# A change to a kernel

A Trainium2 kernel in Tile. Each change is traced through the code before it is run; then its result is given, and at the end why.

## The inputs

From the reference program:

~~~python
D_MODEL = 2048
BATCH = 1
SEQ = 128
DEPTH = 1
DEC_BATCH = 1
DEC_SEQ = 512
PAST_LEN = 256
GRID_W = 64
N_HEADS_A = 8
HEAD_K = 128
HEAD_V = 128
WIDTH_A = N_HEADS_A * HEAD_V
N_GROUPS_B = 8
GROUP_C = 128
WIDTH_B = N_GROUPS_B * GROUP_C
MIX_WIDTH = WIDTH_A + WIDTH_B
SGU_CHUNK = 128
DELTA_CHUNK = 64
SHORT_CONV = 5
FFN_CONV = 3
D_FF = 5632
N_MOD = 6
EPS = 1e-6
QK_WIDTH = N_HEADS_A * HEAD_K
QKV_WIDTH = 2 * QK_WIDTH + WIDTH_A
IN_OFFSETS = (QKV_WIDTH, QKV_WIDTH + WIDTH_A, QKV_WIDTH + WIDTH_A + 2 * N_HEADS_A,
              QKV_WIDTH + WIDTH_A + 4 * N_HEADS_A, QKV_WIDTH + WIDTH_A + 4 * N_HEADS_A + WIDTH_B)
P_IN = QKV_WIDTH + WIDTH_A + 4 * N_HEADS_A + 2 * WIDTH_B
kernel_name = "hybrid_gdn_gmlp_flow_step"
_first_inputs = setup_inputs
_narrow_inputs = setup_inputs
~~~

The reference program's inputs, by name, type and shape:

~~~text
x_prompt: float32 [1, 128, 2048]
x_sample: float32 [1, 512, 2048]
state_fwd: float32 [1, 1, 8, 128, 128]
state_bwd: float32 [1, 1, 8, 128, 128]
c: float32 [1, 2048]
c_ctx: float32 [2048]
w_ada: float32 [1, 2048, 12288]
b_ada: float32 [1, 12288]
norm1_w: float32 [1, 2048]
w_in: float32 [1, 2048, 6176]
conv_a_w: float32 [1, 1, 5, 3072]
a_log: float32 [1, 2, 8]
dt_bias: float32 [1, 2, 8]
gdn_norm_w: float32 [1, 128]
sgu_norm_w: float32 [1, 1024]
sgu_w: float32 [1, 8, 128, 128]
sgu_b: float32 [1, 8, 128]
w_out: float32 [1, 2048, 2048]
norm2_w: float32 [1, 2048]
w_up: float32 [1, 2048, 11264]
ffn_conv_w: float32 [1, 3, 3, 11264]
ffn_conv_b: float32 [1, 11264]
w_down: float32 [1, 5632, 2048]
final_norm_w: float32 [2048]
~~~

## The kernel

This version passes the check below. Parts that the changes do not touch are left out, as marked.

~~~python
from contextlib import ExitStack
import concourse.bass as bass
import concourse.tile as tile
from concourse import mybir
from concourse._compat import with_exitstack
F32 = mybir.dt.float32
F32R = mybir.dt.float32r
AF = mybir.ActivationFunctionType
ALU = mybir.AluOpType
PSUM = bass.MemoryType.PSUM
DRAM = bass.MemoryType.DRAM
D = 2048
KD = 16
TL, TC = 512, 128
T = TL + TC
HALF = 320
H = 8
NF = 44
EPS = 1e-6
CTX_OFF = 516
CONV_LEN = 644
ROWS, GW = 8, 64
LOG = False
class Light:
    def __init__(self, gen, deps=(), lat=0.0):
        self.gen, self.deps, self.lat = gen, deps, lat
        self.ready, self.done = None, None
class Weave:
    def __init__(self):
        self.t = 0.0
        self.lights = []
    def add(self, gen, deps=(), lat=0.0):
        x = Light(gen, deps, lat)
        self.lights.append(x)
        return x
    def _ready(self, x):
        if x.ready is None:
            if any(d.done is None for d in x.deps):
                return None
            x.ready = max([self.t if not x.deps else 0.0] + [d.done for d in x.deps]) + x.lat
        return x.ready
    def _advance(self, x):
        try:
            pe, lat = next(x.gen)
            self.t += pe
            x.ready = self.t + lat
        except StopIteration:
            x.done = self.t
            self.lights.remove(x)
    def poll(self):
        again = True
        while again:
            again = False
            for x in self.lights:
                r = self._ready(x)
                if r is not None and r <= self.t:
                    self._advance(x)
                    again = True
                    break
    def heavy(self, cost):
        self.t += cost
        self.poll()
    def finish(self, *xs):
        t0 = self.t
        while any(x.done is None for x in xs):
            rs = [(self._ready(x), n) for n, x in enumerate(self.lights)]
            r, n = min((r, n) for r, n in rs if r is not None)
            self.t = max(self.t, r)
            self._advance(self.lights[n])
        if LOG and self.t > t0 + 0.5:
            print(f"forced: {t0:.1f} -> {self.t:.1f}")
class Mark:
    def __init__(self, done=None):
        self.done = done
@with_exitstack
def hybrid_step_kernel(ctx: ExitStack, tc: tile.TileContext, i, o):
    nc = tc.nc
    V, S, G, PE, SY = nc.vector, nc.scalar, nc.gpsimd, nc.tensor, nc.sync
    ctx.enter_context(tc.manual_schedule())
    const = ctx.enter_context(tc.tile_pool(name="const", bufs=1))
    actp = ctx.enter_context(tc.tile_pool(name="act", bufs=16))
    wp = ctx.enter_context(tc.tile_pool(name="w", bufs=3))
    dram = ctx.enter_context(tc.tile_pool(name="dram", bufs=1, space=DRAM))
    psA = ctx.enter_context(tc.tile_pool(name="psA", bufs=2, space=PSUM))
    ps1 = ExitStack()
    psG = ps1.enter_context(tc.tile_pool(name="psG", bufs=3, space=PSUM))
    psB = ps1.enter_context(tc.tile_pool(name="psB", bufs=1, space=PSUM))
    wv = Weave()
    def gbank():
        return psG.tile([128, 512], F32, tag="g", name="g")
    def cload(name, shape):
        t = const.tile(shape, F32, name=name)
        SY.dma_start(out=t, in_=i[name])
        return t
    reqs = []
    def want(src, n):
        reqs.append((src, n))
    KP = 512
    for e in range(8):
        want(i["w_sv0"][e], KP)
        if e >= 4:
            want(i["w_h"][e - 4, 0], KP)
    for j in range(4):
        want(i["w_h"][j, 1], KP)
    for m in range(4, 32):
        for hf in range(2):
            want(i["w_h"][m, hf], KP)
    for ci in range(2):
        for pc in range(8):
            want(i["w_sv12"][ci, pc], 272)
    for nm, n in (("w_u", 8), ("w_out", KD)):
        for m in range(n):
            for hf in range(2):
                want(i[nm][m, hf], KP)
    for g in range(NF // 4):
        for n in range(4):
            for m in (2 * (4 * g + n), 2 * (4 * g + n) + 1):
                for hf in range(2):
                    want(i["w_up"][m, hf], KP)
            if n == 0 and g:
                for dp in range(8):
                    want(i["w_down"][g - 1, dp], KP)
    for dp in range(8):
        want(i["w_down"][NF // 4 - 1, dp], KP)
    raws, pieces = {}, {}
    nxt = {"raw": 0, "conv": 0, "use": 0}
    def load_to(r):
        while nxt["raw"] <= min(r, len(reqs) - 1):
            src, n = reqs[nxt["raw"]]
            raw = wp.tile([128, 1024], F32, tag="wraw", name="wraw")
            SY.dma_start(out=raw[:, :2 * n], in_=src)
            raws[nxt["raw"]] = raw
            nxt["raw"] += 1
    def conv_to(p):
        while nxt["conv"] <= min(p, 2 * len(reqs) - 1):
# ... lines 136 to 139 left out
            hi = wp.tile([128, KP], F32R, tag="whi", name="whi", bufs=4)
            lo = wp.tile([128, KP], F32R, tag="wlo", name="wlo", bufs=4)
# ... lines 142 to 147 left out
    def piece():
        p = nxt["use"]
        nxt["use"] += 1
        conv_to(p + 2)
        load_to(p // 2 + 2)
        return pieces.pop(p)
    def new_act(k):
        return (actp.tile([128, T + 2], F32R, tag="ahi", name=f"ahi{k}"),
                actp.tile([128, T + 2], F32R, tag="alo", name=f"alo{k}"))
    def split(src, k):
        hi, lo = new_act(k)
        S.activation(out=hi[:, :T], in_=src, func=AF.Copy)
        V.tensor_tensor(out=lo[:, :T], in0=src, in1=hi[:, :T].bitcast(F32), op=ALU.subtract)
        return hi, lo
    def mm3(outs, wh, wl, xs, first, last, ext=0):
        for n, (a, b) in enumerate(((wl, xs[0]), (wh, xs[1]), (wh, xs[0]))):
            for hh in range(2):
                c = slice(hh * HALF, (hh + 1) * HALF + hh * ext)
                PE.matmul(out=outs[hh], lhsT=a, rhs=b[:, c], start=first and n == 0, stop=last and n == 2)
    def kprod(outs, acts, k0, k1, first, last, ext=0):
        for k in range(k0, k1):
            if k % 4 == 0:
                hi, lo = piece()
            c = slice(k % 4 * 128, (k % 4 + 1) * 128)
            mm3(outs, hi[:, c], lo[:, c], acts[k], first and k == k0, last and k == k1 - 1, ext)
            yield 0.82
    def pa_tile():
        pt = psA.tile([128, 2, 512], F32, tag="pA", name="pA")
        return pt, [pt[:, 0, :HALF], pt[:, 1, :HALF]]
    def proj(acts, k0=0, k1=KD, after=None):
        pt, outs = pa_tile()
        for k, c in enumerate(kprod(outs, acts, k0, k1, True, True), k0):
            wv.heavy(c)
            if after is not None:
                after(k)
        return pt
    c_pad = cload("c_pad", [128, KD, 32])
    S.activation(out=c_pad, in_=c_pad, func=AF.Silu)
    mods = const.tile([128, 6, KD, 2], F32, name="mods")
    scm = const.tile([128, 2, KD, 2], F32, name="scm")
    CH = [[(0, 2 * e), (0, 2 * e + 1), (1, 2 * e), (1, 2 * e + 1)] for e in range(8)]
# ... lines 189 to 193 left out
    cs = {}
    def ada_load_to(p, pool, last):
        while acur["n"] <= min(p, last):
            n = acur["n"]
            w = pool.tile([128, 2, 512], F32, tag="wada", name="wada")
            SY.dma_start(out=w, in_=i["w_ada"][n // 8, n % 8].rearrange("p (a b) -> p a b", a=2))
            aw[n] = w
            acur["n"] += 1
    def ada_piece(pa, ch, pc):
        w = aw.pop(ch * 8 + pc)
        for a in range(2):
            k = pc * 2 + a
            r = 32 * (k % 4)
            PE.matmul(out=pa[r:r + 32, :], lhsT=c_pad[:, k, :], rhs=w[:, a, :],
                      start=k < 4, stop=k >= 12, skip_group_check=True)
    def ada_finish(pa, ch, pool):
        asb = pool.tile([128, 512], F32, tag="asb", name="asb")
        S.activation(out=asb, in_=pa, func=AF.Copy)
        def rest():
# ... lines 213 to 216 left out
            am = pool.tile([128, 4, 2], F32, tag="am", name="am")
# ... lines 218 to 233 left out
    def ada_light(ch0, ch1, pool, spool, gap):
        for ch in range(ch0, ch1):
            pa = psB.tile([128, 512], F32, tag="pa", name="pa")
            for pc in range(8):
                ada_load_to(ch * 8 + pc + 1, pool, ch1 * 8 - 1)
                ada_piece(pa, ch, pc)
                yield 0.43, gap
            rest = ada_finish(pa, ch, spool)
            yield 0.0, 1.5
            rest()
            yield 0.43, gap
    def bcast_row(cols, get):
        a, b = get(), get()
        for c in range(5):
            PE.matmul(out=a[:, c * 128:(c + 1) * 128] if c < 4 else b[:, :128],
                      lhsT=cols[:, c:c + 1].to_broadcast([128, 128]), rhs=cs["ident"],
                      start=True, stop=True)
        return a, b
    def col_sums(acc, get):
        ps = get()
        for c in range(5):
            PE.matmul(out=ps[:, c:c + 1], lhsT=acc[:, c * 128:(c + 1) * 128], rhs=cs["ones"][:, 0:1],
                      start=True, stop=True)
        return ps
    def rsqrt5(ps, scale, eps, pool):
        r = pool.tile([128, 5], F32, tag="rs", name="rs")
        V.tensor_scalar(out=r, in0=ps[:, 0:5], scalar1=scale, scalar2=eps, op0=ALU.mult, op1=ALU.add)
        r2 = pool.tile([128, 5], F32, tag="rs2", name="rs2")
        G.tensor_tensor(out=r2, in0=r, in1=cs["mhalf"][:, 0:5], op=ALU.pow)
        return r2
    def sumsq(acc, src, first, pool, tag="sq"):
        if first:
            S.activation(out=acc, in_=src, func=AF.Square)
        else:
            sq = pool.tile([128, T], F32, tag=tag, name="sq")
            S.activation(out=sq, in_=src, func=AF.Square)
            V.tensor_tensor(out=acc, in0=acc, in1=sq, op=ALU.add)
    svss = const.tile([128, 5, 3], F32, name="svss")
    def sv_outs(n, get):
        a0, _ = pa_tile()
        a1, _ = pa_tile()
        g = get()
        return [a0[:, 0, :n], a0[:, 1, :n], a1[:, 0, :n], a1[:, 1, :n], g[:, :n]]
    def sv_k(outs, k, acts, wts, n):
        hi, lo = wts
        for t in range(5):
            tk = slice(t * 128, (t + 1) * 128)
            xh, xl = acts[k][0][:, tk], acts[k][1][:, tk]
            PE.matmul(out=outs[t], lhsT=xh, rhs=lo, start=k == 0, stop=False)
            PE.matmul(out=outs[t], lhsT=xh, rhs=hi, start=False, stop=False)
            PE.matmul(out=outs[t], lhsT=xl, rhs=hi, start=False, stop=k == KD - 1)
            yield 3 * n / 2400.0
    def sv_finish(outs, ci, col0, n, skip, get):
        for t in range(5):
            g = get()[:, :n]
            S.activation(out=g, in_=outs[t][:, skip:skip + n], func=AF.Gelu_apprx_tanh)
            G.dma_start(out=svd[:, t, col0:col0 + n], in_=g)
            S.activation(out=outs[t][:, skip:skip + n], in_=g, func=AF.Square, accum_out=svss[:, t, ci:ci + 1])
    mixd = dram.tile([KD, 128, T], F32, name="mixd")
    svd = dram.tile([128, 5, 1024], F32, name="svd")
    gcd = dram.tile([80, 128], F32, name="gcd")
    pard = dram.tile([4, 128, 2, HALF], F32, name="pard")
    lbd = dram.tile([2, 128, 160], F32, name="lbd")
    abr = const.tile([128, 5, 32], F32, name="abr")
    hs = []
    with tc.tile_pool(name="start", bufs=1) as sp, tc.tile_pool(name="start2", bufs=2) as sp2, \
            tc.tile_pool(name="start7", bufs=6) as sp7:
        xs, xq = [], []
        for q in range(4):
            t = sp.tile([128, 4, T], F32, name=f"xq{q}")
            SY.dma_start(out=t, in_=i["xT"][:, q * 4:(q + 1) * 4, :])
            xq.append(t)
        cs["ident"] = cload("ident", [128, 128])
        ada_load_to(4, sp7, 63)
        for nm, sh in (("b_ada", [128, 6, KD]), ("n1w", [128, KD])):
            cs[nm] = cload(nm, sh)
        load_to(0)
        for nm, v, n in (("ones", 1.0, 128), ("half", 0.5, 8), ("mhalf", -0.5, 8)):
            cs[nm] = const.tile([128, n], F32, name=nm)
            V.memset(cs[nm], v)
        for nm, sh in (("dmask", [128, 2, 128]), ("n2w", [128, KD]), ("a_log", [128, 16]),
                       ("dt_bias", [128, 16]), ("i16", [128, 16]), ("rmask", [128, 2]), ("lv", [128, 32]),
                       ("nl32", [128, 32]), ("i32", [128, 32]), ("conv_a", [128, 24, 5]),
                       ("gdn_w", [128, 1]), ("sgu_nw", [128, 8])):
            cs[nm] = cload(nm, sh)
        acc = sp.tile([128, T], F32, name="acc")
        for q in range(4):
            for a in range(4):
                xs.append(xq[q][:, a, :])
                sumsq(acc, xq[q][:, a, :], q + a == 0, sp2)
        pa0 = psB.tile([128, 512], F32, tag="pa", name="pa")
        for pc in range(2):
            ada_load_to(pc + 4, sp7, 63)
            ada_piece(pa0, 0, pc)
        r2 = rsqrt5(col_sums(acc, gbank), 1.0 / D, EPS, sp)
        bc = bcast_row(r2, gbank)
        bcs = sp.tile([128, T], F32, name="bcs")
        V.tensor_copy(out=bcs[:, :TL], in_=bc[0])
        V.tensor_copy(out=bcs[:, TL:], in_=bc[1][:, :TC])
        for k in range(2):
            V.tensor_tensor(out=xs[k], in0=xs[k], in1=bcs, op=ALU.mult)
        def modulate_k(k):
            x = xs[k]
            if k > 1:
                V.tensor_tensor(out=x, in0=x, in1=bcs, op=ALU.mult)
            for seg, r in ((slice(0, TL), 0), (slice(TL, T), 1)):
                V.tensor_scalar(out=x[:, seg], in0=x[:, seg], scalar1=scm[:, 0, k, r:r + 1],
                                scalar2=mods[:, 0, k, r:r + 1], op0=ALU.mult, op1=ALU.add)
            hs.append(split(x, k))
        pend = []
        outs = None
        def half_tile(j):
            pt, po = pa_half()
            for _ in kprod(po, hs, 0, 8, True, True):
                yield
            par = wp.tile([128, 1024], F32, tag="wraw", name="par")[:, 0:T].rearrange("p (a b) -> p a b", a=2)
            for hh in range(2):
                S.activation(out=par[:, hh, :], in_=pt[hh][:, :HALF], func=AF.Copy)
            G.dma_start(out=pard[j], in_=par)
        def pa_half():
            pt = [gbank(), gbank()]
            return pt, [p[:, :HALF] for p in pt]
        gq = []
        def g0():
            gq.append(0)
            return xq[3].rearrange("p a b -> p (a b)")[:, 480 * len(gq) - 480:480 * len(gq)]
        def sv_stage(e):
            for a in range(2):
                wts = piece()
                for _ in sv_k(outs, 2 * e + a, hs, wts, KP):
                    yield
            if e == 7:
                for t in range(5):
                    V.tensor_copy(out=abr[:, t, :], in_=outs[t][:, 0:32])
                sv_finish(outs, 0, 0, 480, 32, g0)
            if e >= 4:
                yield from half_tile(e - 4)
        def work(n):
            for _ in range(n):
                while pend:
                    if next(pend[0], 1) is None:
                        break
                    pend.pop(0)
        for e in range(8):
            pa = psB.tile([128, 512], F32, tag="pa", name="pa") if e else pa0
            for pc in range(8):
                if e or pc > 1:
                    ada_load_to(e * 8 + pc + 4, sp7, 63)
                    ada_piece(pa, e, pc)
                if pc == 3 and e:
                    if outs is None:
                        outs = sv_outs(KP, gbank)
                    pend.append(sv_stage(e - 1))
                work(3)
            rest = ada_finish(pa, e, sp2)
# ... lines 389 to 397 left out
    for nm in ("gc", "neg", "es", "egl", "beta"):
        gate[nm] = const.tile([128, 5, 2, H], F32, name=nm)
    dmask = cs["dmask"]
    def gates(gp):
        tri = hp.tile([128, 10, 128], F32, tag="DT", name="tri")[:, 0:4, :]
        G.dma_start(out=tri, in_=i["tri"])
        alog, dtb = cs["a_log"], cs["dt_bias"]
        yield 0.0, 0.0
        a = gp.tile([128, 5, 16], F32, name="a")
        V.tensor_tensor(out=a, in0=abr[:, :, 0:16], in1=dtb.unsqueeze(1).to_broadcast([128, 5, 16]),
                        op=ALU.add)
        e = gp.tile([128, 5, 16], F32, name="e")
        S.activation(out=e, in_=a, func=AF.Abs)
        S.activation(out=e, in_=e, func=AF.Exp, scale=-1.0)
        z = gp.tile([128, 5, 16], F32, name="z")
        V.tensor_scalar(out=z, in0=e, scalar1=2.0, scalar2=None, op0=ALU.add)
        V.reciprocal(out=z, in_=z)
        V.tensor_tensor(out=z, in0=z, in1=e, op=ALU.mult)
        z2 = gp.tile([128, 5, 16], F32, name="z2")
        V.tensor_tensor(out=z2, in0=z, in1=z, op=ALU.mult)
        p = gp.tile([128, 5, 16], F32, name="p")
        V.tensor_scalar(out=p, in0=z2, scalar1=1.0 / 17, scalar2=None, op0=ALU.mult)
        for n in (15, 13, 11, 9, 7, 5, 3):
            V.scalar_tensor_tensor(out=p, in0=p, scalar=1.0 / n, in1=z2, op0=ALU.add, op1=ALU.mult)
        V.scalar_tensor_tensor(out=p, in0=p, scalar=1.0, in1=z, op0=ALU.add, op1=ALU.mult)
        V.tensor_scalar(out=a, in0=a, scalar1=0.0, scalar2=None, op0=ALU.max)
        V.scalar_tensor_tensor(out=a, in0=p, scalar=2.0, in1=a, op0=ALU.mult, op1=ALU.add)
        S.activation(out=alog, in_=alog, func=AF.Exp)
        gl = gp.tile([128, 5, 2, H], F32, name="gl")
        V.scalar_tensor_tensor(out=gl.rearrange("p c d h -> p c (d h)"), in0=a, scalar=-1.0,
                               in1=alog.unsqueeze(1).to_broadcast([128, 5, 16]),
                               op0=ALU.mult, op1=ALU.mult)
        b = gate["beta"].rearrange("p c d h -> p c (d h)")
        S.activation(out=b, in_=abr[:, :, 16:32], func=AF.Exp, scale=-1.0)
        V.tensor_scalar(out=b, in0=b, scalar1=1.0, scalar2=None, op0=ALU.add)
        V.reciprocal(out=b, in_=b)
# ... lines 434 to 440 left out
        V.tensor_copy(out=gate["gc"], in_=pv[0])
        ghc = gp.tile([128, H, 5, 2], F32, name="ghc")
        for d in range(2):
            V.tensor_copy(out=ghc[:, :, :, d], in_=gate["gc"][:, :, d, :].rearrange("p c h -> p h c"))
        S.activation(out=gate["neg"], in_=pv[0], func=AF.Exp)
        V.tensor_scalar(out=gate["neg"], in0=gate["neg"], scalar1=-1.0, scalar2=None, op0=ALU.mult)
        S.activation(out=gate["es"], in_=pv[1], func=AF.Exp)
        S.activation(out=gate["egl"], in_=pv[2], func=AF.Exp)
        yield 1.1, 2.5
        pt = gbank()
        PE.transpose(out=pt[:80, :128], in_=ghc.rearrange("p h c d -> p (h c d)"), identity=cs["ident"])
        gr = hp.tile([128, 128], F32, tag="sqk", name="gr")[:80, :]
        V.tensor_copy(out=gr, in_=pt[:80, :128])
        G.dma_start(out=gcd, in_=gr)
        yield 0.1, 0.0
    hd = ExitStack()
    hp = hd.enter_context(tc.tile_pool(name="hd", bufs=1))
    hp2 = hd.enter_context(tc.tile_pool(name="hd2", bufs=2))
    i16, rmask, lv, nl32, i32 = (cs[n] for n in ("i16", "rmask", "lv", "nl32", "i32"))
    cw, gw, snw = cs["conv_a"], cs["gdn_w"], cs["sgu_nw"]
    pads = []
    for n in range(2):
        pd = hp.tile([128, 648], F32, name=f"pad{n}")
        G.memset(pd, 0.0)
        pads.append(pd)
    UF = hp.tile([128, 10, 128], F32, name="UF")
    G.memset(UF, 0.0)
    T64 = hp.tile([128, 5, 64], F32, name="T64")
    G.memset(T64, 0.0)
    npad = [0]
    def off(c):
        return c * 128 if c < 4 else CTX_OFF
    def blk(b):
        return slice(32 * b, 32 * b + 32)
    pairs = (((0, 1), (2, 3)), ((1, 0), (3, 2)))
    halves = (slice(0, 64), slice(64, 128))
    segs = ((slice(2, 2 + HALF), 0, slice(0, HALF)), (slice(2 + HALF, 2 + TL), 1, slice(0, TL - HALF)),
            (slice(6 + TL, 6 + T), 1, slice(TL - HALF, HALF)))
    def conv(pt, idx, dst, part=None):
        pd = pads[npad[0] % 2]
        npad[0] += 1
        for a, hh, b in segs:
            if part is None:
                S.activation(out=pd[:, a], in_=pt[:, hh, b], func=AF.Copy)
            else:
                V.tensor_tensor(out=pd[:, a], in0=pt[:, hh, b], in1=part[:, hh, b], op=ALU.add)
        yield 0.0, 1.0
        V.tensor_scalar(out=dst, in0=pd[:, 0:CONV_LEN], scalar1=cw[:, idx, 0:1], scalar2=None, op0=ALU.mult)
        for tp in range(1, 5):
            V.scalar_tensor_tensor(out=dst, in0=pd[:, tp:tp + CONV_LEN], scalar=cw[:, idx, tp:tp + 1],
                                   in1=dst, op0=ALU.mult, op1=ALU.add)
            yield 0.0, 0.8
        S.activation(out=dst, in_=dst, func=AF.Silu)
    dload = {}
    def delta_load(h):
        S0 = hp.tile([128, 2, 128], F32, tag="S0", name="S0")
        G.dma_start(out=S0, in_=i["states"][:, h].rearrange("d p e -> p d e"))
        R = hp.tile([128, 10, 128], F32, tag="R", name="R")
        G.dma_start(out=R, in_=gcd[10 * h:10 * h + 10, :].rearrange("u t -> (u t)").unsqueeze(0)
                    .to_broadcast([128, 1280]).rearrange("p (u t) -> p u t", u=10))
        dload[h] = (S0, R)
    def delta(h, KQ, Vt, sg, vfree, tails):
# ... lines 503 to 505 left out
        Kt = hp.tile([128, 5, 128], F32, tag="Kt", name="Kt")
        Vn = hp.tile([128, 5, 128], F32, tag="Vn", name="Vn")
        pk, pc = gbank(), gbank()
# ... lines 509 to 511 left out
        V.tensor_copy(out=Kt[:, 0:4, :], in_=pk.rearrange("p (c t) -> p c t", c=4))
        V.tensor_copy(out=Kt[:, 4, :], in_=pc[:, 0:128])
# ... lines 514 to 517 left out
        vfree.done = wv.t
        ssk = hp.tile([128, 5], F32, tag="ssk", name="ssk")
        sqk = hp.tile([128, 128], F32, tag="sqk", name="sqk")
        for c in range(5):
            S.activation(out=sqk, in_=Kt[:, c, :], func=AF.Square, accum_out=ssk[:, c:c + 1])
        DT = hp.tile([128, 10, 128], F32, tag="DT", name="DT")
# ... lines 524 to 528 left out
        S.activation(out=DT, in_=DT, func=AF.Exp)
        S.activation(out=R[:, 0:8, :], in_=R[:, 0:8, :], func=AF.Exp)
        V.tensor_scalar(out=ssk, in0=ssk, scalar1=EPS, scalar2=None, op0=ALU.add)
        nk = hp.tile([128, 5], F32, tag="nk", name="nk")
        G.tensor_tensor(out=nk, in0=ssk, in1=cs["half"][:, 0:5], op=ALU.pow)
        rk = hp.tile([128, 5], F32, tag="rk", name="rk")
        V.reciprocal(out=rk, in_=ssk)
        rb = hp.tile([128, 5, 2], F32, tag="rb", name="rb")
        V.tensor_tensor(out=rb, in0=beh, in1=rk.unsqueeze(2).to_broadcast([128, 5, 2]), op=ALU.mult)
        rbs = hp.tile([128, 5, 2], F32, tag="rbs", name="rbs")
        V.tensor_tensor(out=rbs, in0=rb, in1=esh, op=ALU.mult)
# ... lines 540 to 542 left out
        LT = hp.tile([128, 10, 128], F32, tag="LT", name="LT")
# ... lines 544 to 559 left out
        Ls = hp.tile([128, 10, 32], F32, tag="s1", name="Ls")
# ... lines 561 to 563 left out
        V.tensor_tensor(out=Ls, in0=Ls, in1=i32.unsqueeze(1).to_broadcast([128, 10, 32]), op=ALU.add)
        Ll = hp.tile([128, 10, 32], F32, tag="s3", name="Ll")
        V.transpose(out=Ll[:, 0::2, :], in_=Ls[:, 0::2, :])
        S.activation(out=Ll[:, 1::2, :], in_=Ls[:, 1::2, :], func=AF.Copy)
# ... lines 568 to 570 left out
        S.activation(out=KQ[:, 1, :], in_=KQ[:, 1, :], func=AF.Square)
        Lr = hp.tile([128, 10, 32], F32, tag="s2", name="Lr")
        V.transpose(out=Lr, in_=Ll)
# ... lines 574 to 577 left out
        scan = hp.tile([128, 20, 128], F32, tag="scan", name="scan")
# ... lines 579 to 584 left out
        W16 = hp.tile([128, 10, 16], F32, tag="W16", name="W16")
        tm = hp.tile([128, 10, 16], F32, tag="tm", name="tm")
        V.tensor_copy(out=W16, in_=i16.unsqueeze(1).to_broadcast([128, 10, 16]))
# ... lines 588 to 592 left out
        W = hp.tile([128, 10, 32], F32, tag="W", name="W")
        V.tensor_scalar(out=W[:, :, 0:16], in0=W16, scalar1=rmask[:, 0:1], scalar2=None, op0=ALU.mult)
        V.tensor_scalar(out=W[:, :, 16:32], in0=W16, scalar1=rmask[:, 1:2], scalar2=None, op0=ALU.mult)
        X = hp.tile([128, 10, 32], F32, tag="X", name="X")
        V.transpose(out=X, in_=W)
        yield 0.0, 1.0
        def quads(a, b):
            ps = gbank()
            p3 = ps[:, 0:320].rearrange("p (u t) -> p u t", u=10)
            for u in range(10):
                for q in range(4):
                    PE.matmul(out=p3[blk(q), u, :], lhsT=a[blk(q), u, :], rhs=b[blk(q), u, :],
                              start=True, stop=True)
            return p3
        p3 = quads(Lr, X)
        P = hp.tile([128, 10, 32], F32, tag="s1", name="P")
        V.tensor_tensor(out=P, in0=p3, in1=lv.unsqueeze(1).to_broadcast([128, 10, 32]), op=ALU.mult)
        yield 1.5, 0.9
        p3 = quads(W, P)
        Tt = hp.tile([128, 10, 32], F32, tag="s2", name="Tt")
        Uu = hp.tile([128, 10, 32], F32, tag="s3", name="Uu")
        V.tensor_tensor(out=Tt[:, 0::2, :], in0=X[:, 0::2, :], in1=p3[:, 0::2, :], op=ALU.add)
        V.tensor_tensor(out=Uu[:, 1::2, :], in0=X[:, 1::2, :], in1=p3[:, 1::2, :], op=ALU.add)
        V.transpose(out=Tt[:, 1::2, :], in_=Uu[:, 1::2, :])
        V.transpose(out=Uu[:, 0::2, :], in_=Tt[:, 0::2, :])
# ... lines 618 to 625 left out
        Q = hp.tile([128, 5, 32], F32, tag="Q", name="Q")
        V.tensor_copy(out=Q, in_=p3)
# ... lines 628 to 658 left out
        Q6 = hp.tile([128, 5, 64], F32, tag="Q6", name="Q6")
        V.tensor_copy(out=Q6, in_=p3)
# ... lines 661 to 667 left out
        S.mul(out=UF[halves[0], 0::2, halves[1]], in_=p3[halves[0]], mul=-1.0)
        V.tensor_scalar(out=UF[halves[1], 1::2, halves[0]], in0=p3[halves[1]], scalar1=-1.0,
                        scalar2=None, op0=ALU.mult)
        yield 1.1, 0.5
        nst = hp.tile([128, 2, 128], F32, tag="nst", name="nst")
        sts = {0: S0[:, 0, :], 7: S0[:, 1, :]}
        for s in range(5):
            cd = [(s, 0), (3 - s, 1)] if s < 4 else [(4, 0), (4, 1)]
            pss, rr, vds = [], [], []
            for c, d in cd:
                ps = gbank()
                pss.append(ps)
                if s < 4:
                    PE.matmul(out=ps[:, 0:128], lhsT=KQ[:, 0, off(c):off(c) + 128], rhs=sts[2 * c + d],
                              start=True, stop=True)
                    r = hp.tile([128, 128], F32, tag=f"r{d}", name="r")
# ... lines 684 to 690 left out
            for n, (c, d) in enumerate(cd):
                PE.matmul(out=pss[n][:, 128:256], lhsT=UF[:, 2 * c + d, :], rhs=rr[n], start=True, stop=True)
                if s != 3:
                    vd = hp.tile([128, 128], F32, tag=f"vd{d}", name="vd")
# ... lines 695 to 702 left out
            for n, (c, d) in enumerate(cd):
                PE.matmul(out=pss[n][:, 256:384], lhsT=Kt[:, c, :], rhs=vds[n], start=True, stop=True)
                if s < 4:
                    u2 = 2 * (c + 1 if d == 0 else c - 1) + d
                    sts[u2] = scan[:, u2, :]
                    V.scalar_tensor_tensor(out=sts[u2], in0=sts[2 * c + d], scalar=eglh[:, c, d:d + 1],
                                           in1=pss[n][:, 256:384], op0=ALU.mult, op1=ALU.add)
                else:
                    V.tensor_copy(out=nst[:, d, :], in_=pss[n][:, 256:384])
            yield 0.43, 0.6
        G.dma_start(out=o["states"][:, h].rearrange("d p e -> p d e"), in_=nst)
        po, pc = gbank(), gbank()
        for c in range(5):
            oo = po[:, c * 128:(c + 1) * 128] if c < 4 else pc[:, 0:128]
            mms = [(scan[:, 8 + 2 * c + d, :], DT[:, 2 * c + d, :]) for d in range(2)]
            if c < 4:
                mms += [(sts[2 * c + d], R[:, 2 * c + d, :]) for d in range(2)]
            for n, (a, b) in enumerate(mms):
                PE.matmul(out=oo, lhsT=a, rhs=b, start=n == 0, stop=n == len(mms) - 1)
        if h + 1 < H:
            delta_load(h + 1)
        tails.append(wv.add(delta_tail(h, KQ, sg, scan, po, pc), lat=0.3))
        yield 3.9, 0.0
    def delta_tail(h, KQ, sg, scan, po, pc):
        y = scan[:, 0:5, :].rearrange("p a b -> p (a b)")
        for seg, pp in ((slice(0, TL), po), (slice(TL, T), pc[:, 0:TC])):
            S.activation(out=y[:, seg], in_=pp, func=AF.Square)
            V.scalar_tensor_tensor(out=sg[:, seg], in0=pp, scalar=gw, in1=sg[:, seg],
                                   op0=ALU.mult, op1=ALU.mult)
        for seg, o0 in ((slice(0, TL), 0), (slice(TL, T), CTX_OFF)):
            V.scalar_tensor_tensor(out=y[:, seg], in0=KQ[:, 1, o0:o0 + seg.stop - seg.start],
                                   scalar=128.0 * 128.0 * EPS, in1=y[:, seg], op0=ALU.mult, op1=ALU.add)
        yield 0.0, 2.6
        ps = col_sums(y, gbank)
        f = rsqrt5(ps, 1.0 / 128, 128.0 * EPS * EPS, hp)
        yield 1.1, 2.6
        b0, b1 = bcast_row(f, gbank)
        V.tensor_tensor(out=sg[:, :TL], in0=sg[:, :TL], in1=b0, op=ALU.mult)
        V.tensor_tensor(out=sg[:, TL:], in0=sg[:, TL:], in1=b1[:, :TC], op=ALU.mult)
        G.dma_start(out=mixd[h], in_=sg)
        yield 1.1, 0.0
    gpool = hd.enter_context(tc.tile_pool(name="gates", bufs=1))
    lg = wv.add(gates(gpool), [Mark(0.0)], 4.0)
    wv.poll()
    deltas, vfree, tails = [], [], []
    for h in range(H):
        if h > 1:
            wv.finish(deltas[h - 2])
            wv.finish(tails[h - 2])
        KQ = hp2.tile([128, 2, CONV_LEN], F32, tag="KQ", name="KQ")
        Vt = hp.tile([128, CONV_LEN], F32, tag="V", name="V")
        sg = hp2.tile([128, T], F32, tag="sg", name="sg")
        cl = []
        for j, dst in enumerate((KQ[:, 1, :], KQ[:, 0, :], Vt, None)):
            part = None
            if h == 0:
                part = hp.tile([128, 10, 128], F32, tag="LT", name="part").rearrange("p a b -> p (a b)")
                part = part[:, 0:T].rearrange("p (a b) -> p a b", a=2)
                G.dma_start(out=part, in_=pard[j])
            pt = proj(hs, 0 if h else 8)
            if h == 0 and j == 0:
                la = wv.add(ada_light(8, 20, hp2, hp, 5.6))
            if j < 3:
                cl.append(wv.add(conv(pt, 3 * h + j, dst, part), cl[-1:] + (vfree[-1:] if j == 2 else [])))
                wv.poll()
            else:
                src = pt[:, :, :HALF]
                if part is not None:
                    V.tensor_tensor(out=part, in0=src, in1=part, op=ALU.add)
                    src = part
                S.activation(out=sg.rearrange("p (a b) -> p a b", a=2), in_=src, func=AF.Silu)
        deps = cl + [lg] + deltas[-1:]
        vfree.append(Mark())
        if h == 0:
            wv.finish(lg)
            delta_load(0)
        deltas.append(wv.add(delta(h, KQ, Vt, sg, vfree[-1], tails), deps, 0.0))
        if LOG:
            print(f"head {h} projected at {wv.t:.1f}", [d.done and round(d.done) for d in deltas])
    def g1():
        return hp2.tile([128, 272], F32, tag="svt", name="svt")
    for ci in (1, 2):
        outs = sv_outs(272, gbank)
        for k in range(KD):
            wts = piece()
            for c in sv_k(outs, k, hs, wts, 272):
                wv.heavy(c)
        sv_finish(outs, ci, 480 + 272 * (ci - 1), 272, 0, g1)
    rsv = hp.tile([128, 5], F32, name="rsv")
    def sv_norm():
        yield 0.0, 3.0
        rs = hp.tile([128, 5], F32, name="rs_sv")
        V.tensor_reduce(out=rs, in_=svss, axis=mybir.AxisListType.X, op=ALU.add)
        V.tensor_scalar(out=rs, in0=rs, scalar1=1.0 / 1024, scalar2=EPS, op0=ALU.mult, op1=ALU.add)
        G.tensor_tensor(out=rsv, in0=rs, in1=cs["mhalf"][:, 0:5], op=ALU.pow)
        yield 0.0, 1.5
    ln = wv.add(sv_norm())
    def sgu(g, pt):
        ug = hp2.tile([128, T], F32, tag="sg", name="ug")
        S.activation(out=ug.rearrange("p (a b) -> p a b", a=2), in_=pt[:, :, :HALF], func=AF.Gelu_apprx_tanh)
        sv = hp.tile([128, CONV_LEN], F32, tag="V", name="sv")[:, 0:T].rearrange("p (t c) -> p t c", t=5)
        SY.dma_start(out=sv, in_=svd[:, :, g * 128:(g + 1) * 128])
        wb = hp2.tile([128, 2, 128], F32, tag="sgwb", name="sgwb")
        SY.dma_start(out=wb, in_=i["sgu_wb"][:, g])
        yield 0.0, 4.0
        V.tensor_tensor(out=sv, in0=sv, in1=rsv.unsqueeze(2).to_broadcast([128, 5, 128]), op=ALU.mult)
# ... lines 809 to 823 left out
    def mix_load():
        for pool, tag, n in ((hp2, "KQ", 2), (hp2, "KQ", 2), (hp, "scan", 4), (hp, "LT", 2), (hp, "DT", 2),
                             (hp, "R", 2), (hp, "Kt", 1), (hp, "Vn", 1)):
            if tag == "KQ":
                t = pool.tile([128, 2, CONV_LEN], F32, tag=tag, name="mixh")[:, :, 0:T]
            else:
                t = pool.tile([128, 5 * n, 128], F32, tag=tag, name="mixh")
                t = t.rearrange("p (a b) c -> p a (b c)", a=n)
            holds.extend(t[:, a, :] for a in range(n))
        for k in range(8):
            (SY if k < 6 else G).dma_start(out=holds[k], in_=mixd[k])
        yield 0.0, 0.0
    ms = []
    def mix_split(k):
        if k < 14:
            ms.append(split(holds[k], k))
# ... lines 840 to 848 left out
    def mix_last(k):
        if k == 14:
            wv.finish(sgs[7])
            ms.append(split(holds[15], 15))
    pt0 = proj(ms, after=mix_last)
    hd.close()
    x1p = ctx.enter_context(tc.tile_pool(name="x1", bufs=1))
    fp = ctx.enter_context(tc.tile_pool(name="ff", bufs=1))
    fp2 = ctx.enter_context(tc.tile_pool(name="ff2", bufs=2))
    x1, h2 = [], []
    fcw = fp.tile([128, 2 * NF, 9], F32, name="fcw")
    SY.dma_start(out=fcw, in_=i["ffn_w"])
    fcb = fp.tile([128, 2 * NF], F32, name="fcb")
    SY.dma_start(out=fcb, in_=i["ffn_b"])
    NP = (ROWS + 2) * (GW + 2)
    fpads = []
    for n in range(2):
        pd = fp.tile([128, NP + TC + 2], F32, name=f"fpad{n}")
        G.memset(pd, 0.0)
        fpads.append(pd)
    def residual(pt, k, m):
        x = x1[k]
        for seg, hh, b, r in ((slice(0, HALF), 0, slice(0, HALF), 0),
                              (slice(HALF, TL), 1, slice(0, TL - HALF), 0),
                              (slice(TL, T), 1, slice(TL - HALF, HALF), 1)):
            V.scalar_tensor_tensor(out=x[:, seg], in0=pt[:, hh, b], scalar=mods[:, m, k, r:r + 1],
                                   in1=x[:, seg], op0=ALU.mult, op1=ALU.add)
    def h2_split(k):
        hi, lo = new_act(k)
        for seg, r in ((slice(0, TL), 0), (slice(TL, T), 1)):
            sc = scm[:, 1, k, r:r + 1]
            S.activation(out=hi[:, seg], in_=x1[k][:, seg], func=AF.Copy, scale=sc)
            V.scalar_tensor_tensor(out=lo[:, seg], in0=x1[k][:, seg], scalar=sc,
                                   in1=hi[:, seg].bitcast(F32), op0=ALU.mult, op1=ALU.subtract)
        V.tensor_copy(out=hi[:, T:], in_=mods[:, 3, k, :])
        V.tensor_tensor(out=lo[:, T:], in0=mods[:, 3, k, :], in1=hi[:, T:].bitcast(F32), op=ALU.subtract)
        h2.append((hi, lo))
    with tc.tile_pool(name="ada2", bufs=2) as ap2, tc.tile_pool(name="ada1", bufs=1) as ap1:
        la = wv.add(ada_light(20, 24, ap2, ap1, 4.4))
        acc = fp.tile([128, T], F32, tag="bcs", name="acc")
        for k in range(KD):
            x = x1p.tile([128, T], F32, name=f"x1_{k}")
# ... lines 891 to 904 left out
    def norm2():
        yield 0.0, 10.0
        r2 = rsqrt5(col_sums(acc, gbank), 1.0 / D, EPS, fp)
        yield 0.6, 2.6
        bc = bcast_row(r2, gbank)
        bcs = fp.tile([128, T], F32, tag="bcs", name="bcs")
        S.activation(out=bcs[:, :TL], in_=bc[0], func=AF.Copy)
        S.activation(out=bcs[:, TL:], in_=bc[1][:, :TC], func=AF.Copy)
        bcss.append(bcs)
        yield 1.1, 0.0
    ln2 = wv.add(norm2())
    with tc.tile_pool(name="gg", bufs=5) as ggp:
        def up(m, tag):
            pt, _ = pa_tile()
            for c in kprod([pt[:, 0, :HALF], pt[:, 1, :HALF + 2]], h2, 0, KD, True, True, 2):
                wv.heavy(c)
            acc = fp2.tile([128, T], F32, tag=tag, name=tag)
            return acc, wv.add(upconv(m, pt, acc), [ln2])
        def upconv(m, pt, acc):
# ... lines 924 to 927 left out
            wsh = fp2.tile([128, 2], F32, tag="wsh", name="wsh")
# ... lines 929 to 958 left out
        def gate_mul(gt, vl, hi, lo):
            S.activation(out=gt, in_=gt, func=AF.Silu)
            yield 0.0, 0.8
            V.tensor_tensor(out=vl, in0=gt, in1=vl, op=ALU.mult)
            S.activation(out=hi, in_=vl, func=AF.Copy)
            yield 0.0, 0.8
            V.tensor_tensor(out=lo, in0=vl, in1=hi.bitcast(F32), op=ALU.subtract)
        def gated(n):
            gt, l1 = up(2 * n, "gt")
            vl, l2 = up(2 * n + 1, "vl")
            hi = ggp.tile([128, T], F32R, tag="ghi", name="ghi")
            lo = ggp.tile([128, T], F32R, tag="glo", name="glo")
            return (hi, lo), wv.add(gate_mul(gt, vl, hi, lo), [l1, l2], 0.0)
        def down(g, gs, ls):
            def part(d, q0, q1):
                (hi, lo), pt = ws[d], pts[d]
                for q in range(q0, q1):
                    c = slice(q * 128, (q + 1) * 128)
                    mm3([pt[:, 0, :HALF], pt[:, 1, :HALF]], hi[:, c], lo[:, c], gs[q], q == 0, q == 3)
                    wv.heavy(0.82)
            ws, pts = {}, {}
            early = 2 if g == NF // 4 - 1 else 0
            wv.finish(*ls[:3])
            for d in range(KD):
                if d not in ws:
                    for e in range(d, max(d + 1, early)):
                        ws[e] = piece()
                        pts[e] = psD.tile([128, 2, 512], F32, tag="d", name="d")
                        part(e, 0, 3)
                    wv.finish(*ls)
                part(d, 3, 4)
                pt = pts[d]
                residual(pt, d, 5)
                if g == NF // 4 - 1:
                    sumsq(facc, x1[d], d == 0, fp2, "vl")
                    S.activation(out=x1[d], in_=x1[d], func=AF.Copy, scale=fnw[:, d:d + 1])
        prev = None
        for g in range(NF // 4):
            cur = []
            for n in range(4):
                cur.append(gated(4 * g + n))
                if g == 0 and n == 0:
                    wv.finish(ln2)
                    ps1.close()
                    psD = ctx.enter_context(tc.tile_pool(name="psD", bufs=2, space=PSUM))
                if n == 0 and prev is not None:
                    down(g - 1, [x[0] for x in prev], [x[1] for x in prev])
            prev = cur
        wv.finish(*[x[1] for x in prev[:3]])
        facc = fp.tile([128, T], F32, tag="bcs", name="facc")
        fnw = fp.tile([128, KD], F32, name="fnw")
        SY.dma_start(out=fnw, in_=i["fnw"])
        down(NF // 4 - 1, [x[0] for x in prev], [x[1] for x in prev])
        pt, _ = pa_tile()
        r2 = rsqrt5(col_sums(facc, lambda: pt[:, 0, :]), 1.0 / D, EPS, fp)
        pt, _ = pa_tile()
        bc = bcast_row(r2, iter([pt[:, 0, :], pt[:, 1, :]]).__next__)
        bcs = fp.tile([128, T], F32, tag="bcs", name="rf")
        S.activation(out=bcs[:, :TL], in_=bc[0], func=AF.Copy)
        V.tensor_copy(out=bcs[:, TL:], in_=bc[1][:, :TC])
        for k in range(KD):
            (G if k % 3 == 1 else V).tensor_tensor(out=x1[k], in0=x1[k], in1=bcs, op=ALU.mult)
            SY.dma_start(out=o["y"][:, k, :], in_=x1[k])
OUTS = {"y": (128, KD, T), "states": (2, H, 128, 128)}
def layout(**x):
    import numpy as np
    x = {k: np.asarray(v) for k, v in x.items()}
    f = np.float32
    A = {}
    xx = np.concatenate([x["x_sample"][0], x["x_prompt"][0]], axis=0)
    A["xT"] = xx.T.reshape(KD, 128, T).transpose(1, 0, 2)
    cp = np.zeros((D, 32), f)
    cp[:, 0] = x["c"][0]
# ... lines 1032 to 1044 left out
    def tiles(w):
        n = w.shape[1] // 128
        return w.reshape(2, 8, 128, n, 128).transpose(3, 0, 2, 1, 4).reshape(n, 2, 128, 1024)
    A["w_h"] = tiles(w[:, :4096]).reshape(4, 8, 2, 128, 1024).transpose(1, 0, 2, 3, 4).reshape(32, 2, 128, 1024)
    A["w_u"] = tiles(w[:, 4128:5152])
    def rows(w):
        return w.reshape(8, 2, 128, w.shape[1]).transpose(0, 2, 1, 3).reshape(8, 128, -1)
# ... lines 1052 to 1063 left out
    u = tiles(x["w_up"][0])
    A["w_up"] = u.reshape(2, NF, 2, 128, 1024).transpose(1, 0, 2, 3, 4).reshape(2 * NF, 2, 128, 1024)
    A["w_down"] = x["w_down"][0].reshape(11, 4, 128, 8, 2, 128).transpose(0, 3, 2, 4, 1, 5).reshape(11, 8, 128, 1024)
    A["ffn_w"] = x["ffn_conv_w"][0].reshape(9, 2, NF, 128).transpose(3, 2, 1, 0).reshape(128, 2 * NF, 9)
    A["ffn_b"] = x["ffn_conv_b"][0].reshape(2, NF, 128).transpose(2, 1, 0).reshape(128, 2 * NF)
    n = np.arange(128)
    A["ident"] = np.eye(128)
    s = np.zeros((128, 2))
    for g in range(4):
        s[32 * g, 0] = s[32 * g + 1, 1] = 1
    A["sel"] = s
    j, t = n[:, None], n[None, :]
    A["tri"] = np.stack([j <= t, j >= t, j > t, j < t], axis=1)
    A["dmask"] = np.stack([np.where(j <= t, 0.0, -1e30), np.where(j >= t, 0.0, -1e30)], axis=1)
    A["i16"] = (n[:, None] % 16 == np.arange(16)[None, :])
    r = n % 32
    A["rmask"] = np.stack([r < 16, r >= 16], axis=1)
    A["i32"] = r[:, None] == np.arange(32)[None, :]
    A["nl32"] = A["i32"] - 1.0
    A["lv"] = (r[:, None] >= 16) & (np.arange(32)[None, :] < 16)
    return {k: np.ascontiguousarray(v, dtype=f) for k, v in A.items()}
def kernel(**inputs):
    import numpy as np
    import concourse.bacc as bacc
    from concourse.bass_utils import run_bass_kernel_spmd
    arrays = layout(**inputs)
    nc = bacc.Bacc("TRN2", target_bir_lowering=False, num_devices=1)
    ins = {k: nc.dram_tensor(f"in_{k}", v.shape, F32, kind="ExternalInput").ap() for k, v in arrays.items()}
    outs = {k: nc.dram_tensor(f"out_{k}", s, F32, kind="ExternalOutput").ap() for k, s in OUTS.items()}
    with tile.TileContext(nc) as tc:
        hybrid_step_kernel(tc, ins, outs)
    r = run_bass_kernel_spmd(nc, [{f"in_{k}": v for k, v in arrays.items()}], core_ids=[0]).results[0]
    y = r["out_y"].transpose(2, 1, 0).reshape(T, D)
    st = r["out_states"]
    return y[None, TL:], y[None, :TL], st[None, None, 0], st[None, None, 1]
~~~

## The check

Each version is built for the chip and then run in the instruction-level simulator with its race detector on. The run must end, and the outputs must be finite and agree with the reference within bounds. A version can fail by a data race, a semaphore race, a deadlock, NaN or inf, wrong values, a read of memory that it has not written, or a refusal by the build. The simulator fills memory that was never written with NaN and refuses most reads of bytes that still belong to an earlier tile. Tile gives a tile its slot at its first write; tiles of one tag take their slots in the order in which the code first writes them, while other ready work may be reordered; a deadlock over slots is found when the kernel is built. The race detector takes semaphore waits and drains, with what follows from them, as order. Queue order serves between TensorE's matmuls and transposes, except in the row-tile case below; on another engine it does not order a compute instruction's write after an earlier compute instruction's read, whatever the distance. It also counts as data races, when nothing orders them, two engines on one PSUM bank and 32-partition quadrant, reads included; two matmuls from different row tiles of one tiling mode into one bank and quadrant; and two Pool instructions in which different Q7 cores both read or both write the same 16 partitions, the cores being counted from each operand's start partition. A wait on an engine's compute instruction covers its earlier compute instructions. Most reads of SBUF or PSUM bytes last written under another tensor's name are refused, padding included.

## Change 1, to the kernel above

~~~diff
--- before.py
+++ after.py
@@ -20,7 +20,11 @@
 CTX_OFF = 516
 CONV_LEN = 644
 ROWS, GW = 8, 64
+NPAR = 5
 LOG = False
+PACK = (("ident", 128), ("b_ada", 6 * KD), ("n1w", KD), ("n2w", KD), ("fnw", KD), ("dmask", 256), ("a_log", 16),
+        ("dt_bias", 16), ("i16", 16), ("rmask", 2), ("lv", 32), ("nl32", 32), ("i32", 32), ("conv_a", 120),
+        ("gdn_w", 1), ("sgu_nw", 8))
 class Light:
     def __init__(self, gen, deps=(), lat=0.0):
         self.gen, self.deps, self.lat = gen, deps, lat
@@ -98,11 +102,11 @@
     KP = 512
     for e in range(8):
         want(i["w_sv0"][e], KP)
-        if e >= 4:
-            want(i["w_h"][e - 4, 0], KP)
-    for j in range(4):
+        if e >= 3:
+            want(i["w_h"][e - 3, 0], KP)
+    for j in range(NPAR):
         want(i["w_h"][j, 1], KP)
-    for m in range(4, 32):
+    for m in range(NPAR, 32):
         for hf in range(2):
             want(i["w_h"][m, hf], KP)
     for ci in range(2):
@@ -292,7 +296,7 @@
     mixd = dram.tile([KD, 128, T], F32, name="mixd")
     svd = dram.tile([128, 5, 1024], F32, name="svd")
     gcd = dram.tile([80, 128], F32, name="gcd")
-    pard = dram.tile([4, 128, 2, HALF], F32, name="pard")
+    pard = dram.tile([NPAR, 128, 2, HALF], F32, name="pard")
     lbd = dram.tile([2, 128, 160], F32, name="lbd")
     abr = const.tile([128, 5, 32], F32, name="abr")
     hs = []
@@ -303,19 +307,19 @@
             t = sp.tile([128, 4, T], F32, name=f"xq{q}")
             SY.dma_start(out=t, in_=i["xT"][:, q * 4:(q + 1) * 4, :])
             xq.append(t)
-        cs["ident"] = cload("ident", [128, 128])
+        pk = const.tile([128, sum(n for _, n in PACK)], F32, name="pk")
+        SY.dma_start(out=pk, in_=i["pk"])
+        o0 = 0
+        for nm, n in PACK:
+            cs[nm] = pk[:, o0:o0 + n]
+            o0 += n
+        for nm, n in (("b_ada", KD), ("conv_a", 5), ("dmask", 128)):
+            cs[nm] = cs[nm].rearrange("p (a b) -> p a b", b=n)
         ada_load_to(4, sp7, 63)
-        for nm, sh in (("b_ada", [128, 6, KD]), ("n1w", [128, KD])):
-            cs[nm] = cload(nm, sh)
         load_to(0)
         for nm, v, n in (("ones", 1.0, 128), ("half", 0.5, 8), ("mhalf", -0.5, 8)):
             cs[nm] = const.tile([128, n], F32, name=nm)
             V.memset(cs[nm], v)
-        for nm, sh in (("dmask", [128, 2, 128]), ("n2w", [128, KD]), ("a_log", [128, 16]),
-                       ("dt_bias", [128, 16]), ("i16", [128, 16]), ("rmask", [128, 2]), ("lv", [128, 32]),
-                       ("nl32", [128, 32]), ("i32", [128, 32]), ("conv_a", [128, 24, 5]),
-                       ("gdn_w", [128, 1]), ("sgu_nw", [128, 8])):
-            cs[nm] = cload(nm, sh)
         acc = sp.tile([128, T], F32, name="acc")
         for q in range(4):
             for a in range(4):
@@ -366,8 +370,8 @@
                 for t in range(5):
                     V.tensor_copy(out=abr[:, t, :], in_=outs[t][:, 0:32])
                 sv_finish(outs, 0, 0, 480, 32, g0)
-            if e >= 4:
-                yield from half_tile(e - 4)
+            if e >= 3:
+                yield from half_tile(e - 3)
         def work(n):
             for _ in range(n):
                 while pend:
@@ -755,11 +759,11 @@
         cl = []
         for j, dst in enumerate((KQ[:, 1, :], KQ[:, 0, :], Vt, None)):
             part = None
-            if h == 0:
+            if 4 * h + j < NPAR:
                 part = hp.tile([128, 10, 128], F32, tag="LT", name="part").rearrange("p a b -> p (a b)")
                 part = part[:, 0:T].rearrange("p (a b) -> p a b", a=2)
-                G.dma_start(out=part, in_=pard[j])
-            pt = proj(hs, 0 if h else 8)
+                G.dma_start(out=part, in_=pard[4 * h + j])
+            pt = proj(hs, 0 if part is None else 8)
             if h == 0 and j == 0:
                 la = wv.add(ada_light(8, 20, hp2, hp, 5.6))
             if j < 3:
@@ -1006,8 +1010,7 @@
             prev = cur
         wv.finish(*[x[1] for x in prev[:3]])
         facc = fp.tile([128, T], F32, tag="bcs", name="facc")
-        fnw = fp.tile([128, KD], F32, name="fnw")
-        SY.dma_start(out=fnw, in_=i["fnw"])
+        fnw = cs["fnw"]
         down(NF // 4 - 1, [x[0] for x in prev], [x[1] for x in prev])
         pt, _ = pa_tile()
         r2 = rsqrt5(col_sums(facc, lambda: pt[:, 0, :]), 1.0 / D, EPS, fp)
@@ -1081,6 +1084,7 @@
     A["i32"] = r[:, None] == np.arange(32)[None, :]
     A["nl32"] = A["i32"] - 1.0
     A["lv"] = (r[:, None] >= 16) & (np.arange(32)[None, :] < 16)
+    A["pk"] = np.concatenate([np.asarray(A.pop(nm), dtype=f).reshape(128, n) for nm, n in PACK], axis=1)
     return {k: np.ascontiguousarray(v, dtype=f) for k, v in A.items()}
 def kernel(**inputs):
     import numpy as np
~~~

### Trace

1. The diff, in order.
 - New `NPAR = 5` and `PACK`.
 - Request list: `w_h[e-3,0]` from e = 3, `w_h[j,1]` for j < 5, then m from 5.
 - `pard` grows to five DRAM blocks.
 - One `const` tile `pk` replaces sixteen small tiles. The `cs[...]` entries become slices, and three are rearranged.
 - `sv_stage` yields `half_tile(e - 3)` from e = 3 (tag `wraw`, two `g` banks each).
 - The head loop takes `part` (pool `hp`, tag `LT`, one slot) when `4 * h + j < NPAR`, and `proj` starts at k = 8 for those.
 - `fnw` comes from `pk`, and `layout` packs the arrays.

2. Do the weight pieces still match their users? Requests run sv0[0], sv0[1], sv0[2], sv0[3], w_h[0,0], sv0[4], w_h[1,0], ..., sv0[7], w_h[4,0].
 - Stage 3 takes two pieces for k = 6 and 7, then `kprod(po, hs, 0, 8, ...)` takes pieces at k = 0 and 4, which is one request.
 - Stage 7 ends with `half_tile(4)` on w_h[4,0].
 - The head loop then takes w_h[0,1] to w_h[3,1] for h = 0, and w_h[4,1] for h = 1, j = 0 with k 8..15. Next is w_h[5,0] for h = 1, j = 1.
 The order agrees with the consumers.

3. Does `half_tile(0)` in stage 3 read `hs` before it exists? It needs hs[0..7]. Stage 3 itself consumes `hs` at 2*3 and 2*3+1, so entries through 7 already exist when it runs. Stages run one after another through `pend[0]`, so the half product follows that stage's own reads.

4. PSUM in that phase: `outs` holds one `g` bank and `pa_half` takes the other two, 3 of 3. A stage now has 10 + 8 = 18 yields, and eight `work(3)` calls offer 24. The half tile evacuates both banks with `S.activation(out=par[:, hh, :] ...)`. Stage 3 has the same demand as stage 4. Whether `rest` also takes a `g` bank is in lines left out.

5. `par` in tag `wraw`: 640 floats fit in 1024. It is written by ScalarE and read by the DMA to `pard[j]`. j reaches 4, inside the five blocks. The read of `pard[4]` comes much later and is of the same DRAM tile, so the tracked write-to-read dependency orders it.

6. The packed constants. Widths: 128 + 96 + 16 + 16 + 16 + 256 + 16 + 16 + 16 + 2 + 32 + 32 + 32 + 120 + 1 + 8 = 803 floats, 3212 bytes per partition, replacing tiles of the same content.
 - `b_ada` 96 becomes 6 x 16, `conv_a` 120 becomes 24 x 5, `dmask` 256 becomes 2 x 128, as the old shapes.
 - Host side, `A.pop(nm)` reshapes each to (128, n) in the same order, then `pk` is concatenated. `fnw` is included. `tri` and `sel` stay separate.
 - `S.activation(out=alog, in_=alog, func=AF.Exp)` writes 16 columns of `pk` in place, and other names read other columns. The first write to `pk` is the single DMA, and all reads follow it under the same tensor.
 - `gw` is still [128, 1], fp32 and 4-byte aligned, legal as a per-partition scalar.
 No fault appears here.

7. `fnw = cs["fnw"]` is read by `scale=fnw[:, d:d + 1]` at the end. `const` stays open for the whole kernel, so the bytes remain valid.

8. The `LT` tag for h = 0. For j = 0..3 each `part` is filled by DMA, read by the `conv` add or by the final add and Silu, and followed by the next. No delta exists yet, since `deltas.append(wv.add(delta(0...` comes after j = 3. One slot serves the four in turn.

9. The `LT` tag for h = 1, j = 0: 4*1 + 0 = 4 < 5, so `part` is taken again. Here `delta(0)` is already a light. The code order is:
 - `part = hp.tile(... tag="LT" ...)` and `G.dma_start(out=part, in_=pard[4])` take the only slot;
 - `pt = proj(hs, 8)` makes eight `wv.heavy(0.82)` calls, each of which polls lights;
 - only afterwards does `conv` emit `V.tensor_tensor(... in1=part[:, hh, b] ...)`, the reads of `part`.
 Can `delta(0)` emit the first write of its own `LT` in between?

10. When is `delta(0)` ready? Its deps are the three convs of head 0 and `lg`.
 - The last conv starts after projection 2 and needs 1.0 + 4 x 0.8 = 4.2 µs, inside the 8 x 0.82 = 6.56 µs of projection 3.
 - `wv.finish(lg)` has closed the gates.
 - With latency 0.0 the delta is ready at the first poll, at k = 8 of head 1's projection. `finish(deltas[h - 2])` applies only for h > 1, so nothing holds it back.

11. How far does it get? Seven further heavy calls give 5.74 µs of scheduler time, plus the PE costs of lights. Before `LT = hp.tile(...)` the printed lines show the copies to Kt, the squares, DT, both Exps and `rk`, `rb`, `rbs`, with no printed yield. The first printed yield follows `V.transpose(out=X, in_=W)`, well after `LT`. Yields in the left-out pieces (503-505, 509-511, 514-517, 524-528, 540-542) cannot be counted. The other printed waits of `delta` and `delta_tail` carry latencies of 0.5 to 2.6 µs, so two such waits would still fit the window, while a longer sum might not.

12. Suppose `LT` comes inside the window. Its first write needs the slot released by `part`, and that release needs the VectorE adds of `conv`. `manual_schedule()` suggests the written order is kept, and those adds come after the delta's work. Whatever other VectorE work behind `LT` falls inside the window is also emitted ahead of the adds. The Trainium skill states that VectorE's queue is strict FIFO. A VectorE instruction at or behind the `LT` write then waits for a later VectorE instruction, which is a cycle. If instead `LT` falls after the window, `conv` is emitted by the poll right after `wv.add(conv(...))`, `part` is freed, and all is well.

13. Later heads: for h = 1, j = 1 and beyond `part` is None and `proj` starts at 0, so only this one tile is exposed.

14. Forecast: weights, packing, banks and DRAM blocks close. The one serious place is `part` for the fifth tile in the single `LT` slot while `delta(0)` is being woven in. On the printed lines delta reaches `LT` before the conv reads `part`, which gives a slot cycle found at build. The unseen yields leave room for a pass.

Verdict before the run: it deadlocks (chance of passing: 36 in 100).

### Result

The version deadlocked.

~~~text
DeadlockException: Deadlock detected!
Tile LT_1801 (needed by I-1805, InstTensorScalarPtr from kernel.py::557) is waiting for a slot of tag 'LT' (without tag= or offset=, a tile's tag is its name) of pool 'hd' (bufs=1); all of that tag's slots are held by part_1697.
If the tiles on a line above must be live at the same time, raise bufs= for their tag or give some of them another tag.
  line 1097, in kernel: with tile.TileContext(nc) as tc:
~~~

## Trying a fix

Step 12's cycle, set up in steps 9 to 11: `part_1697` is head 1's `part`, holding the one `LT` slot; `LT_1801` is `delta(0)`'s tile, first written by I-1805. The fifth part needs other storage. Head 1's `KQ[:, 0, :]` is unused until its `j == 1` conv.

~~~diff
--- before.py
+++ after.py
@@ -761,5 +761,8 @@
             part = None
             if 4 * h + j < NPAR:
-                part = hp.tile([128, 10, 128], F32, tag="LT", name="part").rearrange("p a b -> p (a b)")
+                if h == 0:
+                    part = hp.tile([128, 10, 128], F32, tag="LT", name="part").rearrange("p a b -> p (a b)")
+                else:
+                    part = KQ[:, 0, :]
                 part = part[:, 0:T].rearrange("p (a b) -> p a b", a=2)
                 G.dma_start(out=part, in_=pard[4 * h + j])
~~~

Head 1 no longer claims `LT`, so `delta(0)` can take it during the projection. `KQ` has two slots and row 0 holds 644 floats against 640 needed, so no space is added. The first conv writes row 1; the second overwrites row 0 only after the first is done, with the write-after-read tracked by Tile. The shorter projection shifts the weave, so a later slot or bank conflict remains the main risk. Chance of passing: 84 in 100.

The patched version passed the check.

The run confirms that the fifth `part` in head 1's `KQ[:, 0, :]` builds and agrees with the reference; the patched version was not run on a chip. The patch cures the fault for the check and keeps the whole change. "Head 1 no longer claims `LT`" is too wide: only its `part` stopped, and `delta(1)` still takes `LT`. With `NPAR` of 7 or more, a part for `j == 2` would share row 0 with the output of the `j == 1` conv, and one would destroy the other.

## Why change 1 failed

The deciding rule comes from the code and the build's message: a tile takes its tag's slot at its first write, so in a tag with one slot, where `manual_schedule()` keeps the written order, the holder's last read must not stand behind the next tile's first write on the same engine. Here the adds are emitted after that write, and the build found that they could not run before it. I-1805 is among the left-out lines, so its engine is not printed.

In the passing kernel all four `part` tiles were read before `delta(0)` was added, and that protected them. Head 1 took none, so no `part` held the `LT` slot while `proj` polled that light.

On a chip. The build stops while the instructions are being ordered, so no program exists and nothing reaches a chip.

The trace in hindsight. The forecast was right, and for the real cause. Steps 9 to 12 decided it, and the cycle that they set up holds. Recounted: 803 floats or 3212 bytes, 10 + 8 = 18 yields against 24 offers, 8 x 0.82 = 6.56, 7 x 0.82 = 5.74, and 1.0 + 4 x 0.8 = 4.2 all hold. Step 11 rested on left-out lines, saying the yields there "cannot be counted". The result settles that doubt: `LT` was reached before the adds. Step 4 left the banks taken by `rest` open. The failing build did not settle that, but the patched version passed with the same half tiles, so no bank fault stood behind the first one. The trace named no second fault, and none showed.

To carry over. When a loop condition is widened so that a one-slot tile is filled before a stretch that polls other generators, check whether any of them first writes a tile of the same tag before the filled tile's last read is emitted.
